# A change to a kernel

A Trainium2 kernel in raw Bass. Each change is traced through the code before it is run; then its result is given, and at the end why.

## The inputs

From the reference program:

~~~python
D_MODEL = 1024
BATCH = 1
SEQ = 256
DEPTH = 2
RET_HEADS = 8
RET_DK = 64
RET_DV = D_MODEL // RET_HEADS
RET_CHUNK = 128
RET_ROPE_BASE = 10000.0
ATT_HD = 64
ATT_HEADS = D_MODEL // ATT_HD
ATT_KV_HEADS = 4
WINDOW = 128
ATT_BLOCK = 128
ROPE_DIMS = ATT_HD // 4
ROPE_THETA = 500000.0
PEER_HEADS = 8
PEER_NKEYS = 128
PEER_EXPERTS = PEER_NKEYS * PEER_NKEYS
PEER_QDIM = 256
PEER_TOPK = 16
PEER_CHUNK = 128
EPS = 1e-6
NEG_INF = -1e30
kernel_name = "hybrid_retention_swa_peer_adaln"
_drawn_inputs = setup_inputs
def setup_inputs(seed: int = 0) -> dict:
    key = jax.random.key(seed)
    ks = jax.random.split(key, 18)
    D = D_MODEL
    in_w = 2 * RET_HEADS * RET_DK + 2 * RET_HEADS * RET_DV + ATT_HEADS * ATT_HD + 2 * ATT_KV_HEADS * ATT_HD + 2 * D
    nrm = jax.random.normal
    x = nrm(ks[0], (BATCH, SEQ, D), jnp.float32)
    c = nrm(ks[1], (BATCH, D), jnp.float32)
    positions = (jnp.arange(SEQ, dtype=jnp.int32)[None, :]
                 + jax.random.randint(ks[2], (BATCH, 1), 0, 1024, dtype=jnp.int32))
    ada_w = nrm(ks[3], (DEPTH, D, 6 * D), jnp.float32) * (0.2 * D ** -0.5)
    ada_b = nrm(ks[4], (DEPTH, 6 * D), jnp.float32) * 0.1
    norm1_g = 1.0 + 0.05 * nrm(ks[5], (DEPTH, D), jnp.float32)
    norm2_g = 1.0 + 0.05 * nrm(ks[6], (DEPTH, D), jnp.float32)
    w_in = nrm(ks[7], (DEPTH, D, in_w), jnp.float32) * D ** -0.5
    ret_gn_g = 1.0 + 0.05 * nrm(ks[8], (DEPTH, RET_HEADS * RET_DV), jnp.float32)
    sinks = 0.5 * nrm(ks[9], (DEPTH, ATT_HEADS), jnp.float32)
    w_out = nrm(ks[10], (DEPTH, D, D), jnp.float32) * D ** -0.5
    peer_wq = nrm(ks[11], (DEPTH, D, PEER_HEADS * PEER_QDIM), jnp.float32) * D ** -0.5
    peer_k1 = nrm(ks[12], (DEPTH, PEER_HEADS, PEER_NKEYS, PEER_QDIM // 2), jnp.float32) * (PEER_QDIM // 2) ** -0.5
    peer_k2 = nrm(ks[13], (DEPTH, PEER_HEADS, PEER_NKEYS, PEER_QDIM // 2), jnp.float32) * (PEER_QDIM // 2) ** -0.5
    peer_u = nrm(ks[14], (DEPTH, PEER_EXPERTS, D), jnp.float32) * D ** -0.5
    peer_v = nrm(ks[15], (DEPTH, PEER_EXPERTS, D), jnp.float32) * PEER_HEADS ** -0.5
    final_g = 1.0 + 0.05 * nrm(ks[16], (D,), jnp.float32)
    return {"x": x, "c": c, "positions": positions, "ada_w": ada_w, "ada_b": ada_b,
            "norm1_g": norm1_g, "norm2_g": norm2_g, "w_in": w_in, "ret_gn_g": ret_gn_g,
            "sinks": sinks, "w_out": w_out, "peer_wq": peer_wq, "peer_k1": peer_k1,
            "peer_k2": peer_k2, "peer_u": peer_u, "peer_v": peer_v, "final_g": final_g}
def setup_inputs(seed=0):
    import zlib
    import numpy as np
    out = dict(_drawn_inputs(seed))
    spreads = {}
    factors = {'norm1_g': 5.647, 'norm2_g': 5.557, 'ret_gn_g': 8.0, 'sinks': 32.762}
    for name, (base, spread) in spreads.items():
        noise = np.random.default_rng([zlib.crc32(name.encode()), seed]).standard_normal(out[name].shape)
        drawn = base * np.exp(spread * noise) if base else spread * noise
        out[name] = __import__('jax').numpy.asarray(drawn.astype(out[name].dtype))
    for name, factor in factors.items():
        out[name] = (out[name] * factor).astype(out[name].dtype)
    return out
~~~

## The kernel

This version passes the check below. Parts that the changes do not touch are left out, as marked.

~~~python
from contextlib import ExitStack
import concourse.bass as bass
import concourse.mybir as mybir
import numpy as np
F32 = mybir.dt.float32
F32R = mybir.dt.float32r
F16 = mybir.dt.float16
I32 = mybir.dt.int32
U32 = mybir.dt.uint32
U16 = mybir.dt.uint16
ALU = mybir.AluOpType
ACT = mybir.ActivationFunctionType
AX_X = mybir.AxisListType.X
ds = bass.ds
P = 128
D = 1024
SEQ = 256
DEPTH = 2
EPS = 1e-6
KC = D // P
TB = SEQ // P
RH, RDK, RDV = 8, 64, 128
# ... lines 23 to 31 left out
C_RQ, C_RK, C_RV, C_AQ, C_AK, C_AV, C_GB, C_GA, C_RG = 0, 4, 8, 16, 24, 26, 28, 36, 44
V_HALF = 512
N_WIN = 52
# ... lines 35 to 38 left out
B_WOUT = B_WIN + N_WIN
B_WQ = B_WOUT + N_WOUT
B_U = B_WQ + N_WQ
B_V = B_U + N_U
N_TOKEN = C_AQ - C_RV + C_GB - C_AV
# ... lines 44 to 49 stand in the diff
SUMS_AT = 2
PAIR_AT = 5
RING = 4
LONG = 12
N_MOD = 6 * KC
SH1, SC1, G1, SH2, SC2, G2 = range(0, N_MOD, KC)
MOD_FIRST = 2 * KC
MOD_GROUP = 4
# ... lines 58 to 67 stand in the diff
MOD_L = (MOD_FIRST, MOD_FIRST + MOD_WIN[0] + len(MOD_V_AT[0]))
assert MOD_L[1] + MOD_WIN[1] + len(MOD_V_AT[1]) == DEPTH * N_MOD
assert MOD_L[1] == N_MOD + 2 * KC and not MOD_WIN[0] % 2
V_COPIES = 5
# ... lines 72 to 134 left out
def wide(l, m):
    return l > 0 and (4 <= m < C_RV or C_AQ <= m < C_AV or C_GB <= m < GA_RAW)
def evicted(m):
    if m >= B_WQ:
        return E_WQ + m - B_WQ
    return m - (C_AQ - C_RV) * (m >= C_AQ) - (C_GB - C_AV) * (m >= C_GB)
# ... lines 141 to 168 left out
V_ADAB = 56
V_SINK = V_ADAB + DEPTH * N_MOD
V_C = V_SINK + DEPTH * AH
V_ALL = V_C + KC
# ... lines 173 to 181 left out
class Steps:
    def __init__(self, eng, sem):
        self.eng, self.sem, self.n, self.shift = eng, sem, 0, 0
    def done(self, ins):
        ins.then_inc(self.sem, 1)
        self.n += 1
        return self.n + self.shift
    def wait(self, value=None):
        self.eng.wait_ge(self.sem, self.n + self.shift if value is None else value)
    def link(self, ins):
        self.done(ins)
        self.wait()
# ... lines 194 to 200 left out
def build(nc, x, c, positions, consts, decay, mask, vectors, ada, win, wout, wq, keys, u, v, u_rows, out):
    ctx = ExitStack()
    with ctx:
# ... lines 204 to 210 left out
        h_hi, h_lo = h_both[:, 0], h_both[:, 1]
        raw = sb("raw", [P, RING, D])
        w_hi = sb("w_hi", [P, 2, D], F32R)
        w_lo = sb("w_lo", [P, 2, D], F32R)
# ... lines 215 to 222 left out
        vec = sb("vec", [P, V_ALL])
        mod = sb("mod", [P, DEPTH, N_MOD])
# ... lines 225 to 237 left out
        ps = ctx.enter_context(nc.psum_tensor("ps", [P, 8, 512], F32))
# ... lines 239 to 296 left out
        hi_ready, lo_ready, block_done, out_taken = map(sem, ("hi_ready", "lo_ready", "block_done", "out_taken"))
        small_in, vec_in, c_in, pos_in = map(sem, ("small_in", "vec_in", "c_in", "pos_in"))
        x_in = [sem(f"x_in{a}") for a in range(2)]
        act_step, vec_step, unit_step = map(sem, ("act_step", "vec_step", "unit_step"))
# ... lines 301 to 304 left out
        scale_made, cond_t_ready = sem("scale_made"), sem("cond_t_ready")
# ... lines 306 to 341 left out
        EV = E_ALL
        bank = lambda b: ps[:, b, :]
        E, M, Y = (0, 1), (2, 3), (4, 5, 6, 7)
# ... lines 345 to 350 left out
        def home(m):
            return (M if m < 2 or C_AQ <= m < C_AQ + 2 else E)[m % 2]
        block = ctx.enter_context(nc.Block())
        @block.sync
        def _(sp):
            def load(src, i, j, base, l):
                n = base + RING * i + j
                if isinstance(n, int) and n - RING in RAW:
                    sp.wait_ge(block_done, n - RING + 1)
# ... lines 360 to 369 left out
            def swap(l, g):
                c, half = (2 * g, RDK // 2) if g < 4 else (C_AQ + 2 * (g - 4), AHD // 8)
                ge(sp, rotated, N_ROT * l + g - 1)
                sp.wait_ge(out_taken, l * EV + evicted(c + 1) + 1)
                for at in (0, half, RDK, RDK + half):
                    to = at + half if at % RDK == 0 else at - half
                    sp.dma_start(rot_tmp[to:to + half, g % 2], pj[at:at + half, c:c + 2, :]).then_inc(swap_in[g % 2], 16)
            def mods_first(g, which):
                for a in range(2):
                    n = (SH1, SC1)[which] + 2 * g + a
                    s = MOD_GROUP * g + 2 * which + a
                    by_pe = which and g >= PE_GROUP
                    sp.dma_start(mod_first[:, s, :], ada[0, n]).then_inc(scale_in[g] if by_pe else mod_in0[s], 16)
            def win_first(j):
                load(lambda l, m: win[l, m], j // RING, j % RING, 0, 0)
# ... lines 385 to 387 left out
            for a in range(2):
                half = slice(a * KC // 2, (a + 1) * KC // 2)
                sp.dma_start(xT[:, half, :], x[:, half, :]).then_inc(x_in[a], 16)
# ... lines 391 to 409 stand in the diff
            for l in range(DEPTH):
                base = l * N_BLOCKS
                for q, (count, src) in enumerate(srcs):
# ... lines 413 to 417 left out
                    if q == 0:
                        if l:
                            for j in range(RING):
                                load(src, 0, j, base, l)
                            sp.wait_ge(block_done, l * N_BLOCKS)
                            sp.wait_ge(row_used, 2 * SP_STEPS * l)
                            for a in range(2):
# ... lines 425 to 432 stand in the diff
                                    for a in range(2):
                                        mod_load(MOD_FIRST + a)
                            load(src, m // RING, m % RING, base, l)
                            mods_behind(m)
                            if l == 0 and m == ANGLE_AT + 7:
                                sp.wait_ge(trig_made, 2)
                                sp.dma_start(trig_dram, words(W_TRIG, 4 * SEQ)).then_inc(trig_out, 16)
                            for g in range(N_ROT):
                                if m == (SWAP_BEHIND[l][g] if g < 4 else C_AQ + 2 * (g - 4) + 5):
                                    swap(l, g)
                        first = N_WIN // RING
# ... lines 444 to 484 left out
                    if q == 1:
                        sp.wait_ge(att_out, TB * (l + 1))
# ... lines 487 to 493 left out
        def _(pool):
            def pair_squares(q):
                for k in (0, 2, 4):
                    sq_wait(pool, q, k + 1)
                    nc.gpsimd.tensor_tensor(sq[:, k, :], sq[:, k, :], sq[:, k + 1, :], ALU.add).then_inc(sq_paired, 1)
# ... lines 499 to 530 left out
        def _(act):
            st = Steps(act, act_step)
            def round_hi(n, j):
                act.wait_ge(raw_in[j], (n - j) * (16 // RING) + 16)
                ge(act, block_done, n - 3 if isinstance(n, int) and n - 2 in RAW else n - 1)
                nc.scalar.copy(w_hi[:, j % 2, :], raw[:, j, :]).then_inc(hi_ready, covered(n))
            def take(n, dst, func, m):
                act.wait_ge(block_done, n + 1)
                nc.scalar.activation(dst, bank(home(m))[:, 0:SEQ], func).then_inc(out_taken, 1)
# ... lines 540 to 542 left out
            nc.scalar.activation(cond_t[:], vec[:, V_C:V_C + KC], ACT.Sigmoid).then_inc(sig_c, 1)
# ... lines 544 to 567 left out
            def root(q):
                act.wait_ge(ssq_ready, q + 1)
                nc.scalar.activation(rs[:, 0, :], bank(E[1])[:, 0:SEQ], ACT.Abs_reciprocal_sqrt, bias=eps,
                                     scale=1.0 / D).then_inc(root_ready, 1)
            def norm(q, sh, n):
                l = q // 2
                if q:
                    for a, b in LIFT_ORDER:
                        if a is not None:
                            lift(q, a)
                        if b is not None:
                            square_x(q, b)
                        if a == 3:
                            round_hi(n + 3, (n + 3) % RING)
                else:
# ... lines 583 to 597 stand in the diff
                act.wait_ge(angles, 2 * a + 2)
# ... lines 599 to 611 stand in the diff
                    act.wait_ge(block_done, l * N_BLOCKS + C_GB)
                    nc.scalar.copy(vtok[:, :, D:VW], bank(M[1]).rearrange("p (t n) -> p t n", t=TB)).then_inc(v_copied, 1)
                def copy_ret(g):
                    if l == 0 and g == 0:
# ... lines 616 to 621 left out
                def square(g):
                    act.wait_ge(gn_mean, 4 * l + g + 1)
                    for i in range(4 * g, 4 * g + 4):
                        nc.scalar.activation(junk, ro_tok[:, i, :], ACT.Square, bias=moment[:, 1, i:i + 1],
                                             accum_out=moment[:, 2, i:i + 1]).then_inc(gn_sq, 1)
                        act.wait_ge(gn_sq, TB * RH * l + i + 1)
# ... lines 628 to 643 left out
                def exps(b, g):
                    w = P * (b + 1)
                    sm = small[:, b]
                    if g == 0:
                        act.wait_ge(att_max, TB * l + b + 1)
# ... lines 649 to 653 left out
                def copy_p(b, g):
                    act.wait_ge(att_turned, 12 * l + 4 * b + g + 1)
                    if b == 0:
                        o = p_t[0][:, 4 * g:4 * g + 4, 0, :]
                        i_ = bank(M[g % 2]).rearrange("p (h n) -> p h n", h=4)
                    else:
                        o = p_t[1][:, 2 * g:2 * g + 2, :, :]
                        i_ = bank(M[g % 2]).rearrange("p (h k n) -> p h k n", h=2, k=2)
                    nc.scalar.copy(o, i_).then_inc(att_copied, 1)
                def merged_hi(g):
                    act.wait_ge(merged, 4 * l + g + 1)
                    o = h_hi[:, 2 * g:2 * g + 2, :] if g else p_hi[:]
# ... lines 666 to 677 stand in the diff
                        nc.scalar.copy(pj[:, m:m + 1, :], bank(home(m))[:, SEQ:2 * SEQ]).then_inc(wide_copied, 1)
                    elif not (C_RV <= m < C_AQ or C_AV <= m < C_GB):
                        if wide(l, m - 1):
                            act.wait_ge(out_taken, l * EV + evicted(m))
                        take(n, pj[:, m:m + 1, :], func, m)
                    if l == 0 and m == ANGLE_AT + 3:
                        turn_angles(1)
                    if m in (11, 15):
                        copy_v((m - 11) // 4)
# ... lines 687 to 711 left out
                    if m in (41, 42):
                        gb = pj[:, C_GB + 4 * (m - 41):C_GB + 4 * (m - 40), :]
                        act.wait_ge(out_taken, l * EV + evicted(GA_RAW))
# ... lines 715 to 720 left out
                act.wait_ge(block_done, l * N_BLOCKS + N_WIN)
# ... lines 722 to 733 left out
                def copy_scores(pair):
                    for g in (2 * pair, 2 * pair + 1):
                        act.wait_ge(score_ready, 8 * l + g + 1)
                        unit = PH * (g % 2) + 2 * pair
                        nc.scalar.copy(score[:, unit:unit + 2, :],
                                       bank(M[g % 2]).rearrange("p (a n) -> p a n", a=2)).then_inc(score_copied, 1)
                for m in range(N_WQ):
# ... lines 741 to 744 left out
                    if m >= N_WQ - KC:
                        k = m - (N_WQ - KC)
                        act.wait_ge(h_ready, KC * (2 * l + 2))
                        nc.scalar.activation(h_full[:, k, :], hf[:, k, 0:DENSE], ACT.Identity,
                                             bias=mod[:, l, SH2 + k:SH2 + k + 1]).then_inc(hfull_ready, 1)
# ... lines 750 to 756 left out
                def hot(b):
# ... lines 758 to 764 left out
                    st.wait()
# ... lines 766 to 776 left out
                for m in range(N_U):
# ... lines 778 to 799 left out
                    if m not in FIRST_U:
                        nc.scalar.activation(o, bank(E[m % 2])[:, 0:nd], ACT.Gelu).then_inc(out_taken, 1)
                    if m == 2:
                        copy_scores(3)
                    if m in (TOK_COPY_AT, TOK_COPY_AT + 1):
# ... lines 805 to 808 left out
                        nc.scalar.copy(h_own[TAIL, 512 * half:512 * (half + 1)], bank(M[half])[TAIL]).then_inc(tok_copied, 1)
# ... lines 810 to 814 left out
                def outputs(i, end=False):
                    for j in range(RING):
                        m = RING * i + j
                        n = l * N_BLOCKS + B_V + m
                        if j % 2 == 0 and not (end and j) and not (isinstance(m, int) and m < V_PLAIN):
                            act.wait_ge(block_done, n)
# ... lines 821 to 835 left out
        def _(dve):
            st = Steps(dve, vec_step)
            us = Steps(dve, unit_step)
            tt, ts, stt = nc.vector.tensor_tensor, nc.vector.tensor_scalar, nc.vector.scalar_tensor_tensor
            def low(n, j):
                dve.wait_ge(hi_ready, n + 1)
                tt(w_lo[:, j % 2, :], raw[:, j, :], w_hi[:, j % 2, :].bitcast(F32), ALU.subtract).then_inc(lo_ready, covered(n))
# ... lines 843 to 876 left out
            tt(cond[:], cond[:], sig, ALU.mult).then_inc(cond_ready, 1)
# ... lines 878 to 881 left out
            tt(cond_t[:], cond_t[:], vec[:, V_C:V_C + KC], ALU.mult).then_inc(cond_t_ready, 1)
# ... lines 883 to 894 left out
            def h_low(q, sh, k):
                dve.wait_ge(hhi_ready, KC * q + k + 1)
                stt(h_lo[:, k, :], hf[:, k, :], mod[:, q // 2, sh + k:sh + k + 1], h_hi[:, k, :].bitcast(F32),
                    ALU.add, ALU.subtract).then_inc(h_ready, 1)
            def first_mods(g):
                by_pe = g >= PE_GROUP
                mine = 2 if by_pe else MOD_GROUP
                at = MOD_GROUP * (g % 2)
                for j in range(mine):
                    dve.wait_ge(mod_in0[MOD_GROUP * g + j], 16)
                    row = mod_first[:, MOD_GROUP * g + j, :]
                    nc.vector.tensor_tensor_reduce(row, row, cond[:], 1.0, 0.0, ALU.mult, ALU.add,
                                                   mod_sum[:, at + j:at + j + 1]).then_inc(mod_used, MOD_GROUP // mine)
                dve.wait_ge(mod_used, MOD_GROUP * (g + 1))
                def both(row, first):
# ... lines 910 to 921 stand in the diff
            def scale_pair(q, n):
                dve.wait_ge(block_done, n + 2)
                dst = qt if q % 2 else pj
                tt(dst[:, 0:2, :], ps[:, M[0]:M[1] + 1, 0:SEQ], rstd.unsqueeze(1).broadcast_to([P, 2, SEQ]), ALU.mult)
                nc.vector.tensor_copy(lift_shift[:], ps[:, M[0]:M[1] + 1, SEQ]).then_inc(pair_scaled, 1)
            def norm(q, gain, sc, sh, n):
                l = q // 2
                if q:
                    for k in range(4, KC):
                        dve.wait_ge(x_ready, KC * (q - 1) + k + 1)
                        tt(sq[:, k, :], xT[:, k, :], xT[:, k, :], ALU.mult).then_inc(sq_own, 1)
                    for a in (2, 3):
                        low(n + a, (n + a) % RING)
                    rstd_chain(q)
                for k in range(KC):
                    if q == 0 and k % 2 == 0:
# ... lines 938 to 948 stand in the diff
                        h_low(q, sh, k - 1)
                if q:
                    h_low(q, sh, KC - 1)
            for l in range(DEPTH):
                norm(2 * l, V_N1 + KC * l, SC1, SH1, l * N_BLOCKS)
                if l:
                    dve.wait_ge(trig_in, 16 * l)
                def rotate(g):
                    a = 0 if g < 4 else 2
                    c = 2 * g if g < 4 else C_AQ + 2 * (g - 4)
# ... lines 959 to 966 left out
                    tt(rot_tmp[:, g % 2], rot_tmp[:, g % 2], sinb, ALU.mult).then_inc(sin_done, 1)
                    dve.wait_ge(sin_done, N_ROT * l + g + 1)
                    st.wait()
                    tt(x2, x2, rot_tmp[:, g % 2], ALU.add).then_inc(rotated, 1)
                def decayed(h):
# ... lines 972 to 974 left out
                    tt(ds_t[:, h, :], bank(4 + h % 2)[:, 0:DW], decay_t[:, h, :], ALU.mult).then_inc(ret_decayed, 1)
# ... lines 976 to 979 left out
                def norm_terms():
                    dve.wait_ge(gn_std, l + 1)
                    st.link(nc.vector.reciprocal(moment[:, 3, :], moment[:, 3, :]))
                    tt(moment[:, 0, :], moment[:, 1, :], moment[:, 3, :], ALU.mult).then_inc(gn_shift, 1)
# ... lines 984 to 994 left out
                def shift(b):
                    sm = small[:, b]
                    dve.wait_ge(att_masked, 8 * (TB * l + b + 1))
                    st.done(ts(sm[:, 1, :], sm[:, 0, :], -1.0, None, ALU.mult))
                    tt(sm[:, 3, :], sink, sm[:, 0, :], ALU.subtract).then_inc(att_max, 1)
                def probs(b, g):
# ... lines 1001 to 1003 left out
                    dve.wait_ge(att_exp, 4 * (TB * l + b) + g + 1)
# ... lines 1005 to 1009 left out
                def take_att(b):
                    dve.wait_ge(att_out, TB * l + b + 1)
                    dve.wait_ge(gates_in, 3 * l + 2)
                    for i in range(2):
                        tt(hf[:, 4 * i:4 * i + 4, P * b:P * (b + 1)],
                           bank((6 if b == 0 else 4) + i).rearrange("p (a t) -> p a t", a=4),
                           pj[:, C_GB + 4 * i:C_GB + 4 * i + 4, P * b:P * (b + 1)], ALU.mult).then_inc(att_taken, 1)
                def merge(g):
# ... lines 1018 to 1020 left out
                    dve.wait_ge(out_taken, l * EV + evicted(C_RG + 2 * g + 1) + 1)
# ... lines 1022 to 1026 left out
                    tt(h2, h2, r2, ALU.add).then_inc(merged, 1)
                def merged_lo(g):
# ... lines 1029 to 1031 left out
                    tt(lo2, hf[:, h2, :], hi2.bitcast(F32), ALU.subtract).then_inc(mlo_ready, 1)
                def mod_at(m):
                    if m in MOD_AT[l]:
                        k = MOD_AT[l].index(m)
                        dve.wait_ge(mod_in1[k % 2], 16 * (MOD_WIN[0] // 2 * l + k // 2 + 1))
                        mod_block(MOD_L[l] + k, (mod_ring_wq if m >= B_WQ + Q_FIRST else mod_ring1)[:, k % 2, :])
                def add_wide(m):
                    at = [j for j in range(N_WIN) if wide(l, j)].index(m)
                    dve.wait_ge(wide_copied, at + 1)
                    tt(pj[:, m, :], pj[:, m, :], bank(home(m))[:, 0:SEQ], ALU.add).then_inc(out_taken, 1)
                for m in range(N_WIN):
# ... lines 1043 to 1049 stand in the diff
                    if m in ROTATE_AT[l]:
                        rotate(ROTATE_AT[l].index(m))
                    at = m - RET_AT[l]
                    if at in (1, 3, 5, 7):
# ... lines 1054 to 1064 left out
                            masked((m - 29) // 4, 2 * ((m - 29) % 4) + j)
                    if m in (32, 36):
                        shift((m - 32) // 4)
                    if 34 <= m < 38:
# ... lines 1069 to 1076 stand in the diff
                        merged_lo(0)
                merged_lo(1)
                for k in range(N_WOUT - 1):
                    low(l * N_BLOCKS + B_WOUT + k + 1, (k + 1) % RING)
# ... lines 1081 to 1089 left out
                for k in range(KC):
                    if k < KC - 2:
                        dve.wait_ge(mix_done, 3 * l + k // 2 + 1)
                    else:
                        dve.wait_ge(block_done, l * N_BLOCKS + B_WQ)
                    stt(xT[:, k, :], bank(4 + k // 2)[:, SEQ * (k % 2):SEQ * (k % 2 + 1)],
                        mod[:, l, G1 + k:G1 + k + 1], xT[:, k, :], ALU.mult, ALU.add).then_inc(x_ready, 1)
# ... lines 1097 to 1242 left out
                for m in range(N_U):
# ... lines 1244 to 1257 left out
                    if m == N_U1:
# ... lines 1259 to 1261 left out
                        tt(gt, gt, sums.unsqueeze(2).broadcast_to([P, UNITS, TOPK]), ALU.mult).then_inc(gates_ready, 1)
                        dve.wait_ge(gates_ready, l + 1)
                        stage_weights()
                    if m == TURN_AT + 1:
# ... lines 1266 to 1268 left out
                        nc.vector.tensor_copy(rt[:, 1, :], bank(M[0])[:, 0:SEQ]).then_inc(choices_ready, 1)
# ... lines 1270 to 1290 left out
                def add_low(p):
                    dve.wait_ge(block_done, n0 + N_V - N_NARROW + p)
                    for k in (2 * p - 2, 2 * p - 1):
                        stt(xT[:, k, :], bank(YC[k])[:, nd:nd + SEQ], mod[:, l, G2 + k:G2 + k + 1], xT[:, k, :],
                            ALU.mult, ALU.add).then_inc(y_low, 1)
# ... lines 1296 to 1321 left out
                for k in range(KC):
                    if k < KC - 1:
                        dve.wait_ge(y_done, (KC - 1) * l + k + 1)
                    else:
                        dve.wait_ge(block_done, (l + 1) * N_BLOCKS)
                    to = xT[:, k, 0:nd]
                    stt(to, bank(YC[k])[:, 0:nd], mod[:, l, G2 + k:G2 + k + 1], to, ALU.mult, ALU.add).then_inc(x_ready, 1)
# ... lines 1329 to 1332 left out
        def _(pe):
            mm, turn = nc.tensor.matmul, nc.tensor.transpose
            def project(n, e, j, both=False, nd=SEQ, behind=2, to=None, then=None):
                s = j % 2
                pe.wait_ge(hi_ready, n + 1)
                if e is not None:
                    ge(pe, out_taken, e - behind + 1)
                full = bank(E[s] if to is None else to)
                o = full[:, 0:nd]
                for k in range(KC):
                    w = w_hi[:, s, P * k:P * (k + 1)]
                    if both:
                        mm(full.rearrange("p (a t) -> p a t", a=2), w, h_both[:, :, k, :], start=(k == 0), stop=False,
                           skip_group_check=True)
                    else:
                        mm(o, w, h_hi[:, k, 0:nd], start=(k == 0), stop=False)
                        mm(o, w, h_lo[:, k, 0:nd], start=False, stop=False)
                pe.wait_ge(lo_ready, n + 1)
                for k in range(KC):
                    last = mm(o, w_lo[:, s, P * k:P * (k + 1)], h_hi[:, k, 0:nd], start=False, stop=(k == KC - 1),
                              skip_group_check=both)
                if then:
                    last = then()
                last.then_inc(block_done, 1)
            def first_scales(g):
                if g == PE_GROUP:
                    pe.wait_ge(cond_t_ready, 1)
                pe.wait_ge(scale_in[g], 16 * 2)
                for a in range(2):
                    for k in range(KC):
# ... lines 1363 to 1386 stand in the diff
                pe.wait_ge(shift_ready, q)
                if q % 2 == 0:
                    pe.wait_ge(x_ready, KC * (q - 1) + M[1] + 1)
                for k in range(KC):
                    pe.wait_ge(lift_ready, KC * (q - 1) + k + 1)
                    for s in range(2):
                        last = mm(bank(M[s])[:, 0:LW], raw[:, s, P * k:P * (k + 1)], lifted[:, k, :], start=(k == 0),
                                  stop=(k == KC - 1))
                        if k == KC - 1:
                            last.then_inc(block_done, 1)
                    if k == SUMS_AT:
                        square_sums(q)
            def project_pair(q, n, e):
# ... lines 1400 to 1406 left out
                pe.wait_ge(hi_ready, n + 2)
                ge(pe, out_taken, e)
                pe.wait_ge(lo_ready, n + 1)
# ... lines 1410 to 1419 left out
                with_lo(0, KC - 1).then_inc(block_done, 1)
                pe.wait_ge(lo_ready, n + 2)
                for k in range(KC):
                    low_with_hi(1, k)
                with_lo(1, KC - 1).then_inc(block_done, 1)
            def add_half(j):
                return mm(bank(EU[j % 4])[:, 0:DENSE], ident_r, p_both[:, 1, j % 2, 0:DENSE], start=False, stop=True,
                          skip_group_check=True)
            def project_wide(l, m, j, after_wide=True):
                s, n = j % 2, l * N_BLOCKS + B_U + m
                pe.wait_ge(hi_ready, n + 1)
                pe.wait_ge(out_taken, l * EV + E_U + m - 2)
# ... lines 1432 to 1435 left out
                pe.wait_ge(lo_ready, n + 1)
                for k in range(KC):
                    last = mm(o[:, 0:DENSE], w_lo[:, s, P * k:P * (k + 1)], h_hi[:, k, 0:DENSE], start=False, stop=False,
                              skip_group_check=True)
# ... lines 1440 to 1442 left out
                last.then_inc(block_done, 1)
            def project_plain(l, m, behind=2, then=None):
# ... lines 1445 to 1447 left out
                pe.wait_ge(out_taken, l * EV + E_U + m - behind + 1)
# ... lines 1449 to 1453 left out
                last.then_inc(block_done, 1)
# ... lines 1455 to 1471 left out
            first_scales(PE_GROUP)
            for l in range(DEPTH):
                if l:
# ... lines 1475 to 1481 stand in the diff
                    o = [bank(b) for b in (M, E)[f]]
                    def part(t, c, w, h):
                        return mm(o[t], h[:, 2 * q + c, P * t:P * (t + 1)], w[:, s, V_HALF * c:V_HALF * (c + 1)],
                                  start=(q == 0 and c == 0 and w is w_hi and h is h_hi),
                                  stop=(q == 3 and c == 1 and w is w_lo))
                    pe.wait_ge(hi_ready, n + 1)
                    for t in range(TB):
                        if l and q == 0:
                            pe.wait_ge(out_taken, l * EV + (C_RV - 1 if f else 1) + t)
                        for c in range(2):
                            part(t, c, w_hi, h_hi)
                            part(t, c, w_hi, h_lo)
                    pe.wait_ge(lo_ready, n + 1)
# ... lines 1495 to 1497 left out
                    last.then_inc(block_done, 1)
                def project_av(m):
                    n = l * N_BLOCKS + m
                    s, r = m % 2, m - C_AV
                    def part(t, c, w, h):
                        return mm(bank(M[1])[:, SEQ * t:SEQ * (t + 1)], h[:, 4 * r + c, P * t:P * (t + 1)],
                                  w[:, s, SEQ * c:SEQ * (c + 1)],
                                  start=(r == 0 and c == 0 and t == 0 and w is w_hi and h is h_hi),
                                  stop=(r == 1 and c == 3 and w is w_lo), skip_group_check=True)
                    pe.wait_ge(hi_ready, n + 1)
# ... lines 1508 to 1513 left out
                    pe.wait_ge(lo_ready, n + 1)
# ... lines 1515 to 1517 left out
                    last.then_inc(block_done, 1)
# ... lines 1519 to 1568 left out
                def turn_p(b, g):
                    hs = 4 // (b + 1)
                    pe.wait_ge(att_prob, 4 * (TB * l + b) + (g * hs + hs - 1) // 4 + 1)
# ... lines 1572 to 1579 left out
                def att_sum(b):
                    pe.wait_ge(att_copied, 12 * l + 4 * b + 4 * (b + 1))
                    if b:
                        pe.wait_ge(att_masked, 8 * TB * (l + 1))
                    else:
                        pe.wait_ge(gn_scaled, 4 * (l + 1))
                    for h in range(AH):
                        kv = h // (AH // AKV)
                        o = ps[AHD * (h % 2):AHD * (h % 2 + 1), (4 if b else 6) + h // 8, P * (h // 2 % 4):P * (h // 2 % 4 + 1)]
                        for kb in range(b + 1):
# ... lines 1590 to 1596 stand in the diff
                        project_av(m)
# ... lines 1598 to 1604 stand in the diff
                    if at in (4, 6, 8, 10):
                        ret_sum((at - 4) // 2)
                    if 18 <= at < 22:
                        turn_ret(at - 18)
                    if 29 <= m < 37:
                        att_score((m - 29) // 4, (m - 29) % 4)
                    if 35 <= m < 39:
                        turn_p(0, m - 35)
# ... lines 1613 to 1620 stand in the diff
                    s = k % 2
                    begin, close = k == 0, k == N_WOUT - 1
                    pe.wait_ge(hi_ready, n + 1)
                    pe.wait_ge(mlo_ready, 4 * l + k // 2 + 1)
                    def part(m, which):
                        w = (w_hi, w_hi, w_lo)[which][:, s, P * m:P * (m + 1)]
                        hi, lo = (h_hi[:, k, :], h_lo[:, k, :]) if k >= 2 else (p_hi[:, k, :], p_lo[:, k, :])
                        return mm(bank(4 + m // 2)[:, SEQ * (m % 2):SEQ * (m % 2 + 1)], w, (hi, lo, hi)[which],
                                  start=begin and which == 0 and m % 2 == 0, stop=close and which == 2,
                                  skip_group_check=True)
                    if close:
                        pe.wait_ge(lo_ready, n + 1)
# ... lines 1633 to 1638 left out
                    else:
# ... lines 1640 to 1642 left out
                        pe.wait_ge(lo_ready, n + 1)
                        for m in range(KC):
                            last = part(m, 2)
                    last.then_inc(block_done, 1)
                pe.wait_ge(out_taken, l * EV + E_WIN)
                lifted_pair(2 * l + 1, l * N_BLOCKS + B_WQ)
                project_pair(2 * l + 1, l * N_BLOCKS + B_WQ + 2, l * EV + E_WQ)
                def scores(pair):
                    if pair == 0:
                        pe.wait_ge(keys_in, 16 * (l + 1))
                    pe.wait_ge(out_taken, l * EV + E_WQ + 4 * pair + 4)
# ... lines 1654 to 1725 left out
                def plain_y(m, n):
# ... lines 1727 to 1729 left out
                    for c in (2, 3, 4, 5, 6, 7, 0, 1):
                        if m == 0 and c == 0:
                            pe.wait_ge(out_taken, l * EV + E_U + N_U)
                        last = mm(bank(YC[c])[:, 0:nd], raw[:, m, P * c:P * (c + 1)], acts[:, m, 0:nd], start=(m == 0), stop=False,
                                  skip_group_check=True)
                    last.then_inc(block_done, 1)
                def outputs_y(i, blocks, first=False, last_ones=False):
                    for j in range(blocks):
# ... lines 1738 to 1742 left out
                        pe.wait_ge(hi_ready, n + 1)
# ... lines 1744 to 1746 left out
                        if p >= 0:
                            held = (2 * p - 2, 2 * p - 1) if p else ()
                            for which in range(3):
                                if which == 2:
                                    pe.wait_ge(lo_ready, n + 1)
# ... lines 1752 to 1758 left out
                        else:
                            for c in (2, 3, 4, 5, 6, 7, 0, 1):
                                both_y(j, c)
                            pe.wait_ge(lo_ready, n + 1)
                            for c in range(KC):
                                last = part_y(j, c, 2)
                        last.then_inc(block_done, 1)
                def sum_mixed():
                    pe.wait_ge(row_used, 2 * SP_STEPS * (l + 1))
                    for c in range(KC):
                        mm(bank(YC[c])[:, 2 * nd:2 * nd + N_SPARSE], mixed[:, P * c:P * (c + 1)], sel[0:SP_ROWS], start=False, stop=False,
                           skip_group_check=True)
# ... lines 1771 to 1778 left out
                pe.wait_ge(hi_ready, n + 1)
                pe.wait_ge(lo_ready, n + 1)
                q = 2 * l + 2
                for c in range(KC):
                    for which in range(3):
                        last = part_y(RING - 1, c, which)
                    last.then_inc(block_done if c == KC - 1 else y_done, 1)
# ... lines 1786 to 1808 left out
def kernel(x, c, positions, ada_w, ada_b, norm1_g, norm2_g, w_in, ret_gn_g, sinks, w_out,
# ... lines 1810 to 1812 left out
    arr = {k: np.asarray(a) for k, a in dict(
# ... lines 1814 to 1816 left out
    def blocks(w):
        l, d, n = w.shape
        return w.reshape(l, d // P, P, n // P, P).transpose(0, 3, 2, 1, 4).reshape(l, n // P, P, d)
    def cols(a):
        return a.reshape(-1, P).T
    con, decay, mask = constants()
    widths = dict(rq=512, rk=512, rv=1024, rg=1024, aq=1024, ak=256, av=256, ga=1024, gb=1024)
    at, start = {}, 0
    for name, w in widths.items():
        at[name] = np.arange(start, start + w)
        start += w
    heads = [h for a in (0, 8) for j in range(4) for h in (a + j, a + 4 + j)]
# ... lines 1829 to 1837 stand in the diff
    vec = np.concatenate([
        cols(arr["norm1_g"]), cols(arr["norm2_g"]), cols(arr["ret_gn_g"]), cols(arr["final_g"]), cols(arr["ada_b"]),
        np.broadcast_to(arr["sinks"].reshape(1, -1), (P, DEPTH * AH)), cols(arr["c"])], axis=1)
    ada = arr["ada_w"].transpose(0, 2, 1).reshape(DEPTH, N_MOD, P, D).copy()
    by_pe = slice(SC1 + 2 * PE_GROUP, SC1 + KC)
    ada[0, by_pe] = blocks(arr["ada_w"])[0, by_pe]
    ins = {
        "x": arr["x"].reshape(SEQ, KC, P).transpose(2, 1, 0),
        "c": arr["c"].reshape(D),
        "positions": arr["positions"].reshape(SEQ),
# ... lines 1848 to 1868 left out
~~~

## The check

Each version is built for the chip and then run in the instruction-level simulator with its race detector on. The run must end, and the outputs must be finite and agree with the reference within bounds. A version can fail by a data race, a semaphore race, a deadlock, NaN or inf, wrong values, a read of memory that it has not written, or a refusal by the build. The simulator fills memory that was never written with NaN and refuses most reads of bytes that still belong to an earlier tile.

## Change 1, to the kernel above

~~~diff
--- before.py
+++ after.py
@@ -44,6 +44,7 @@
 E_WIN = N_WIN - N_TOKEN
 E_WQ, E_U, E_ALL = E_WIN, E_WIN + N_WQ, E_WIN + N_WQ + N_U
 N_BLOCKS = B_V + N_V
+N_FIRST = 2 * KC
 LIFTED = {base + s for base in (B_WQ, N_BLOCKS, N_BLOCKS + B_WQ) for s in range(2)}
 LIFT_ORDER = ((0, 0), (1, 1), (None, 2), (None, 3), (2, None), (3, None), (4, None), (5, None), (6, None), (7, None))
 LW = SEQ + 1
@@ -58,10 +59,12 @@
 MOD_WQ = tuple(B_WQ + m for m in (1, 2, 3, 4, 5, 6, 8, 10, 12, 14))
 MOD_AT = ((16, 18, 19, 21, 23, 25, 27, 30, 31, 32, 33, 37, 38, 39, 40, 41, 42, 43, 44, 45, 47, 49, 51, 52, 53, 54) + MOD_WQ,
           (5, 7, 9, 11, 12, 13, 14, 16, 18, 19, 21, 23, 25, 27, 29, 30, 31, 32, 42, 43, 47, 49, 51, 52) + MOD_WQ[:8])
-ROTATE_AT = ((9, 10, 11, 12), (4, 6, 8, 10))
-SWAP_BEHIND = ((12, 12, 14, 15), (5, 7, 9, 11))
-RET_AT = (14, 10)
-ANGLE_AT = 13
+ROTATE_AT = ((17, 18, 19, 20), (4, 6, 8, 10))
+SWAP_BEHIND = ((18, 18, 20, 20), (5, 7, 9, 11))
+RET_AT = (20, 10)
+ANGLE_AT = 16
+ATT_SUM_AT = ((43, 44), (40, 43))
+TAKE_ATT_AT = ((45, 46), (44, 45))
 PE_GROUP = 3
 MOD_WIN = tuple(len(at) for at in MOD_AT)
 MOD_V_AT = ((86, 92, 98, 104, 110, 116) + tuple(N_U + m for m in (4, 10, 60, 119, 120, 124)), ())
@@ -391,19 +394,18 @@
             sp.dma_start(vec[:], vectors).then_inc(vec_in, 16)
             for which in range(2):
                 mods_first(0, which)
-            win_first(0)
+            for j in (0, 1):
+                win_first(j)
             mods_first(3, 1)
-            win_first(1)
-            for which in range(2):
-                mods_first(1, which)
-            win_first(2)
-            win_first(3)
-            for which in range(2):
-                mods_first(2, which)
-            win_first(4)
-            win_first(5)
+            for j in (2, 3):
+                win_first(j)
+            for g in (1, 2):
+                for which in range(2):
+                    mods_first(g, which)
+            for j in range(RING, 2 * RING):
+                win_first(j)
             mods_first(3, 0)
-            for j in (6, 7):
+            for j in range(2 * RING, N_FIRST):
                 win_first(j)
             srcs = [(N_WIN, lambda l, m: win[l, m]), (N_WOUT, lambda l, m: wout[l, m]),
                     (N_WQ, lambda l, m: wq[l, m]), (N_U, lambda l, m: u[l, m]), (N_V, lambda l, m: v[l, m])]
@@ -425,8 +427,8 @@
                                 mod_load(MOD_L[l] + a)
                             sp.wait_ge(trig_out, 16)
                             sp.dma_start(words(W_TRIG, 4 * SEQ), trig_dram).then_inc(trig_in, 16)
-                        for m in range(RING if l else KC, N_WIN):
-                            if m == (RING if l else KC + 2):
+                        for m in range(RING if l else N_FIRST, N_WIN):
+                            if m == (RING if l else N_FIRST + 2):
                                 sp.dma_start(words(W_DECAY, RH * DW), decay).then_inc(tables_in, 16)
                                 sp.dma_start(mask_t, mask).then_inc(tables_in, 16)
                                 if l == 0:
@@ -583,15 +585,15 @@
                     squares(q)
                 root(q)
                 for k in range(KC):
-                    if q == 0 and k % 2 == 0:
-                        round_hi(k, k % RING)
+                    if q == 0:
+                        round_hi(2 * k, 2 * k % RING)
                     if q and k == PAIR_AT + 1:
                         take_pair(q, qt if q % 2 else pj)
                     act.wait_ge(scaled_x, KC * q + k + 1)
                     nc.scalar.activation(h_hi[:, k, :], hf[:, k, :], ACT.Identity, bias=mod[:, l, sh + k:sh + k + 1]
                                          ).then_inc(hhi_ready, 1)
-                    if q == 0 and k % 2:
-                        round_hi(k, k % RING)
+                    if q == 0:
+                        round_hi(2 * k + 1, (2 * k + 1) % RING)
                     if q == 0 and k == 1:
                         turn_angles(0)
             def turn_angles(a):
@@ -599,13 +601,13 @@
                 nc.scalar.activation(words(W_TRIG + 2 * a * SEQ, 2 * SEQ), tw[a][:, 0:2, :].rearrange("p a t -> p (a t)"),
                                      ACT.Sin).then_inc(trig_made, 1)
             def take_eight(n, dst):
-                act.wait_ge(block_done, n + KC)
+                act.wait_ge(block_done, n + N_FIRST)
                 for a in range(KC // 2):
                     nc.scalar.copy(dst[:, 2 * a:2 * a + 2, :], bank(4 + a).rearrange("p (a t) -> p a t", a=2)).then_inc(out_taken, 2)
             for l in range(DEPTH):
                 norm(2 * l, SH1, l * N_BLOCKS)
                 def copy_v(f):
-                    act.wait_ge(block_done, l * N_BLOCKS + C_RV + 4 * (f + 1))
+                    act.wait_ge(block_done, l * N_BLOCKS + C_RV + 4 * (f + 1) if l else N_FIRST - 1)
                     for t in range(TB):
                         nc.scalar.copy(vtok[:, t, V_HALF * f:V_HALF * (f + 1)], bank((M, E)[f][t])).then_inc(v_copied, 1)
                 def copy_av():
@@ -666,12 +668,14 @@
                     nc.scalar.copy(o, hf[:, 2 * g:2 * g + 2, :]).then_inc(mhi_ready, 1)
                 for m in range(N_WIN):
                     n = l * N_BLOCKS + m
-                    if m >= (2 if l else KC - 2):
+                    if m >= (2 if l else N_FIRST - 2):
                         round_hi(n + 2, (m + 2) % RING)
                     func = ACT.Copy if m < GA_RAW else ACT.Sigmoid if m < C_RG else ACT.Silu
-                    if l == 0 and m == KC - 1:
+                    if l == 0 and m == N_FIRST - 1:
+                        for f in range(2):
+                            copy_v(f)
                         take_eight(0, pj[:, 0:KC, :])
-                    if m < (2 if l else KC):
+                    if m < (2 if l else N_FIRST):
                         continue
                     if wide(l, m):
                         act.wait_ge(block_done, n + 1)
@@ -910,12 +914,12 @@
                     return row[:, first:first + 2 * KC].rearrange("p (w k) -> p w k", w=2)[:, 0:mine // 2, 2 * g:2 * g + 2]
                 st.done(tt(both(mod[:, 0, :], SH1), mod_sum[:, at:at + mine].rearrange("p (w k) -> p w k", k=2),
                            both(vec, V_ADAB + SH1), ALU.add))
-                if by_pe:
-                    n = SC1 + 2 * g
-                    dve.wait_ge(scale_made, g - PE_GROUP + 1)
-                    st.done(tt(mod[:, 0, n:n + 2], bank(2 + g - PE_GROUP)[:, 0:2], vec[:, V_ADAB + n:V_ADAB + n + 2], ALU.add))
                 st.wait()
                 gains(0, V_N1, SC1, 2 * g, 2 * g + 2)
+            def take_scales(g):
+                n = SC1 + 2 * g
+                dve.wait_ge(scale_made, g - PE_GROUP + 1)
+                st.link(tt(mod[:, 0, n:n + 2], bank(2 + g - PE_GROUP)[:, 0:2], vec[:, V_ADAB + n:V_ADAB + n + 2], ALU.add))
             def shifts(q):
                 sh = SH2 if q % 2 else SH1
                 nc.vector.tensor_copy(lifted[:, :, SEQ], mod[:, q // 2, sh:sh + KC]).then_inc(shift_ready, 1)
@@ -938,11 +942,13 @@
                         first_mods(k // 2)
                         if k == 0:
                             rstd_chain(q)
+                            take_scales(PE_GROUP)
                     scale(k).then_inc(scaled_x, 1)
                     if q == 0 and k % 2:
                         for a in (k - 1, k):
                             h_low(q, sh, a)
-                            low(a, a % RING)
+                            for b in (2 * a, 2 * a + 1):
+                                low(b, b % RING)
                     if q and k == PAIR_AT:
                         scale_pair(q, n)
                     if q and k:
@@ -1043,7 +1049,7 @@
                     n = l * N_BLOCKS + m
                     if m and wide(l, m - 1):
                         add_wide(m - 1)
-                    if m >= (3 if l else KC - 1):
+                    if m >= (3 if l else N_FIRST - 1):
                         low(n + 1, (m + 1) % RING)
                     if l == 0 and m in (ANGLE_AT, ANGLE_AT + 1):
                         angle(1, m - ANGLE_AT)
@@ -1069,8 +1075,8 @@
                         probs(0, m - 34)
                     if 38 <= m < 42:
                         probs(1, m - 38)
-                    if m in (44, 45):
-                        take_att(m - 44)
+                    if m in TAKE_ATT_AT[l]:
+                        take_att(TAKE_ATT_AT[l].index(m))
                     if m in (46, 48, 50):
                         merge((m - 46) // 2)
                     if m == 47:
@@ -1363,24 +1369,31 @@
                         last = mm(bank(2 + g - PE_GROUP)[:, a:a + 1], mod_first[:, MOD_GROUP * g + 2 + a, P * k:P * (k + 1)],
                                   cond_t[:, k:k + 1], start=(k == 0), stop=(k == KC - 1))
                 last.then_inc(scale_made, 1)
-            def project_eight():
+            def project_first():
                 for k in range(KC):
-                    s = k % 2
-                    def part(m, w, h):
-                        return mm(bank(4 + m // 2)[:, SEQ * (m % 2):SEQ * (m % 2 + 1)], w[:, s, P * m:P * (m + 1)], h[:, k, :],
-                                  start=(k == 0 and m % 2 == 0 and w is w_hi and h is h_hi),
-                                  stop=(k == KC - 1 and w is w_lo), skip_group_check=True)
-                    pe.wait_ge(hi_ready, k + 1)
+                    def values(w, h, start=False, stop=False):
+                        for t in range(TB):
+                            for c in range(2):
+                                last = mm(bank((M, E)[c][t]), h[:, k, P * t:P * (t + 1)], w[:, 0, V_HALF * c:V_HALF * (c + 1)],
+                                          start=start, stop=stop)
+                        return last
+                    def heads(w, h, start=False, stop=False):
+                        for m in range(KC):
+                            last = mm(bank(4 + m // 2)[:, SEQ * (m % 2):SEQ * (m % 2 + 1)], w[:, 1, P * m:P * (m + 1)], h[:, k, :],
+                                      start=start and m % 2 == 0, stop=stop, skip_group_check=True)
+                        return last
+                    pe.wait_ge(hi_ready, 2 * k + 1)
                     pe.wait_ge(hhi_ready, k + 1)
-                    for m in range(KC):
-                        part(m, w_hi, h_hi)
+                    values(w_hi, h_hi, start=k == 0)
+                    pe.wait_ge(hi_ready, 2 * k + 2)
+                    heads(w_hi, h_hi, start=k == 0)
                     pe.wait_ge(h_ready, k + 1)
-                    for m in range(KC):
-                        part(m, w_hi, h_lo)
-                    pe.wait_ge(lo_ready, k + 1)
-                    for m in range(KC):
-                        last = part(m, w_lo, h_hi)
-                    last.then_inc(block_done, 1)
+                    values(w_hi, h_lo)
+                    heads(w_hi, h_lo)
+                    pe.wait_ge(lo_ready, 2 * k + 1)
+                    values(w_lo, h_hi, stop=k == KC - 1).then_inc(block_done, 1)
+                    pe.wait_ge(lo_ready, 2 * k + 2)
+                    heads(w_lo, h_hi, stop=k == KC - 1).then_inc(block_done, 1)
             def lifted_pair(q, n):
                 for s in range(2):
                     pe.wait_ge(raw_in[s], n * (16 // RING) + 16)
@@ -1475,7 +1488,7 @@
                     lifted_pair(2 * l, l * N_BLOCKS)
                     project_pair(2 * l, l * N_BLOCKS + 2, l * EV)
                 else:
-                    project_eight()
+                    project_first()
                 def project_v(m):
                     n = l * N_BLOCKS + m
                     s, f, q = m % 2, (m - C_RV) // 4, (m - C_RV) % 4
@@ -1590,7 +1603,7 @@
                             last = mm(o, vtok[:, kb, D + AHD * kv:D + AHD * (kv + 1)], p_t[b][:, h, kb, :],
                                       start=(kb == 0), stop=(kb == b))
                     last.then_inc(att_out, 1)
-                for m in range(4 if l else KC, N_WIN):
+                for m in range(4 if l else N_FIRST, N_WIN):
                     if C_RV <= m < C_AQ:
                         project_v(m)
                     elif C_AV <= m < C_GB:
@@ -1598,7 +1611,7 @@
                     else:
                         if C_AQ <= m < C_AQ + 4:
                             pe.wait_ge(v_copied, V_COPIES * l + m - C_AQ + 1)
-                        project(l * N_BLOCKS + m, l * EV + evicted(m) if m >= 4 else None, m % RING, wide(l, m), to=home(m))
+                        project(l * N_BLOCKS + m, l * EV + evicted(m) if m >= (4 if l else C_AQ + 4) else None, m % RING, wide(l, m), to=home(m))
                     at = m - RET_AT[l]
                     if at in (0, 2, 4, 6):
                         ret_score(at // 2)
@@ -1613,8 +1626,8 @@
                     if 39 <= m < 43:
                         turn_p(1, 2 * (m - 39))
                         turn_p(1, 2 * (m - 39) + 1)
-                    if m in (40, 43):
-                        att_sum((m - 40) // 3)
+                    if m in ATT_SUM_AT[l]:
+                        att_sum(ATT_SUM_AT[l].index(m))
                 pe.wait_ge(att_taken, 4 * (l + 1))
                 for k in range(N_WOUT):
                     n = l * N_BLOCKS + B_WOUT + k
@@ -1829,9 +1842,10 @@
     at["aq"] = at["aq"].reshape(AH, AHD)[heads].reshape(-1)
     order = np.concatenate([at[n] for n in ("rq", "rk", "rv", "aq", "ak", "av", "gb", "ga", "rg")])
     win = blocks(arr["w_in"][:, :, order])
-    win[0, :KC] = arr["w_in"][0][:, order[:D]].reshape(KC, P, D)
     rv, av = (arr["w_in"][:, :, at[n]] for n in ("rv", "av"))
     win[:, C_RV:C_AQ] = rv.reshape(DEPTH, 4, 2, P, 2, V_HALF).transpose(0, 4, 1, 3, 2, 5).reshape(DEPTH, C_AQ - C_RV, P, D)
+    win[0, 0:N_FIRST:2] = rv[0].reshape(KC, P, D)
+    win[0, 1:N_FIRST:2] = arr["w_in"][0][:, order[:D]].reshape(KC, P, D)
     win[:, C_AV:C_GB] = av.reshape(DEPTH, 2, 4, P, SEQ).transpose(0, 1, 3, 2, 4).reshape(DEPTH, C_GB - C_AV, P, D)
     keys = np.stack([arr["peer_k1"], arr["peer_k2"]], axis=2)
     u5 = arr["peer_u"].reshape(DEPTH, NKEYS, NKEYS, KC, P)
~~~

### Trace

1. Hunks in order.
- Constants: `N_FIRST = 16`; layer 0 values of `ROTATE_AT`, `SWAP_BEHIND`, `RET_AT`, `ANGLE_AT` move later; `ATT_SUM_AT` and `TAKE_ATT_AT` are new.
- Sync queue: order of the first loads; 16 blocks precede the general loop; tables load at m = 18.
- ACT: two `round_hi` per k; `take_eight` and both `copy_v` at m = 15.
- DVE: `take_scales` split out of `first_mods`; two `low` per a; the loop's `low` from m = 15; `take_att` indexed.
- PE: `project_first` writes banks 0 to 3 (values) and 4 to 7 (heads); loop from 16; eviction wait from m = 20; `att_sum` indexed.
- Host: even layer 0 blocks hold rv rows, odd ones the rq/rk rows.

2. Host layout. `rv[0].reshape(KC, P, D)` puts rows 128k to 128k+127 in block 2k, and `order[:D]` (512 + 512 columns) goes to block 2k+1. Both assignments come after the general `win[:, C_RV:C_AQ]`, which fills 8 to 15, so layer 0 blocks 0 to 15 end as the new ones and layer 1 is untouched. Block 2k lies in slot 0 and 2k+1 in slot 1, as `w[:, 0, ...]` and `w[:, 1, ...]` read them.

3. Arithmetic of `values`: h chunk k (128 tokens) times w rows of chunk k, 512 columns, into `bank((M, E)[c][t])`. `copy_v(f)` reads `bank((M, E)[f][t])` into `vtok[:, t, V_HALF * f:...]`, so they match. Each of the four banks is filled by its own 512-column group, started at k = 0 and stopped by the `w_lo` pass at k = 7. `heads` packs two groups per bank and starts only even m; the Trainium skill's PSUM page allows this, since the odd group finds its bits clear and overwrites.

4. Does `values` overwrite the scale product in bank 2 before it is read? `first_scales(3)` writes `bank(2)[:, 0:2]`. `take_scales` waits `scale_made` 1 and `link` waits for completion; only then comes `scale(0)`, then `scaled_x` 1, ACT's `hhi_ready` 1, and PE's `pe.wait_ge(hhi_ready, k + 1)`. Ordered. `root` reads bank 1 before `root_ready`, ahead of the same chain. `gains` for g = 3 comes later on DVE, after the link.

5. Do the 16 blocks deadlock? k = 0: ACT rounds 0, writes h_hi[0], rounds 1. DVE scales 0 and 1, then `h_low(0)`, `low(0)`, `low(1)`. PE finishes blocks 0 and 1, `block_done` 2. ACT's `round_hi(2)` waits 1 and `round_hi(3)` waits 2; both come. DVE's `h_low(1)` needs hhi 2, behind `round_hi(2)`, which needs only `low(0)`. Closed.

6. A middle trip: k = 3, blocks 6 and 7. `round_hi(6)` waits `block_done` 5, needing `low(4)`; DVE issues `low(4)`, `low(5)` before `h_low(3)`. The last trip, k = 7, has `round_hi(14)` waiting for 13, given by `low(12)` before `h_low(7)`. `low(n)` writes a `w_lo` slot whose previous reader is block n-2; `hi_ready` n+1 follows the wait for `block_done` n-1, so that block has ended.

7. Loads. The full guard in `load` is left out. If a raw slot waits for its `low`, load 4 needs `low(0)` and load 15 needs `low(11)` at k = 5. `mods_first(3, 0)` sits before load 8, so `first_mods(3)` at k = 6 receives its rows. No circle.

8. Hand-over. ACT at m = 14 rounds 16 (waits 15), at m = 15 rounds 17 (waits 16). The precedence in `copy_v` gives 15 for layer 0: the `values` increment at k = 7 is the fifteenth. `take_eight` waits 16 and adds 8 to `out_taken`. Then `continue`, so the later `m in (11, 15)` does not repeat the copies. `v_copied` remains 5 per layer with `copy_av`.

9. Is an eviction wait missing for m = 16 to 19, where `e` is None? Their banks are M[0], M[1], E[0], E[1]; `v_copied` waits of 1, 2, 3, 4 match the order of `copy_v`. At m = 20, e = 12 and PE waits 11, which includes block 18, the last user of E[0]. Banks 4 to 7 were emptied by then (8 of those 11). Closed.

10. Rotations. SP at m = 18 swaps 0 and 1, needing `out_taken` 4; this follows `take_eight`, whose blocks and whose `round_hi(17)` are already loaded. Swap 2 at m = 20 needs `rotated` 1, swap 3 needs 2: DVE rotates at 17 and 18. DVE at 19 needs raw 20, loaded before swap 2. DVE at 20 needs raw 21, behind swap 3, which needs only the rotation at 18. `turn_angles(1)` on ACT at 19 needs the DVE angles of 16 and 17; SP waits for `trig_made` 2 only after load 23.

11. Tables and mods. DVE's first `MOD_AT` entry is 16, and SP issues the first two `mod_load` at the start of m = 18. SP gets there after load 17, so DVE's wait closes unless `mods_behind(17)` waits for that same use. Its body is left out; a circle there cannot be settled.

12. Retention beside attention. `ret_score` is at m = 20 to 26, `decayed` at 21 to 27, `ret_sum` at 24 to 30, while `att_score` starts at 29, now before `ret_sum(3)`. Its banks are left out. If it takes 4 and 5, does it race with the DVE read of the last decays? PE's project(29) waits `lo_ready` 30, from `low(29)` at DVE m = 28, behind the decays of m = 27 in DVE's strict FIFO. That orders the PSUM reads. Aliasing between `ds_t` and attention buffers is not visible.

13. Attention sums. Layer 0 `turn_ret` ends at m = 41; `att_sum(0)` at 43 waits `gn_scaled` 4. ACT can reach m = 43, since `round_hi(45)` needs `block_done` 44, given by PE before the sum. `take_att` at DVE 45 and 46 follows the sums at 43 and 44, and `take_att(1)` stands ahead of `merge(0)` in the same trip. Layer 1 keeps its old positions.

14. Weighing: all printed counts close. The riskiest new access is `values` into banks 0 to 3, closed before by the `hhi_ready` wait and after by `v_copied`. The remaining risk is a deadlock or alias in the left-out mod and retention lines. The forecast is a pass.

Verdict before the run: it passes the check (chance of passing: 73 in 100).

### Result

The version passed the check.

## Why change 1 passed

A near version failed with a data race:

~~~text
PsumBankConflict: PSUM bank conflict (core 0): DVE READ(ps) and the earlier PE WRITE(ps) both use PSUM bank 2, partitions 0-31, and nothing orders them: the earlier instruction is PE instruction #229 and engine DVE is only synchronized with PE instructions through #204.
Prior Instruction I-11166 :  PE Matmult wait:S[lo_ready]>=11 out=[dt.float32@ps_set+1024:[[4096, 128], [1, 512]]] in=[dt.float32r@w_lo_set:[[2048, 128], [1, 512]], dt.float32r@h_both_set+1280:[[4096, 128], [1, 128]]] start_tensor_calc=False stop_tensor_calc=False tile_size=(128, 128) tile_position=(0, 0) 
[cut]
~~~

From that version to this one:

~~~diff
--- before.py
+++ after.py
@@ -61,8 +61,9 @@
           (5, 7, 9, 11, 12, 13, 14, 16, 18, 19, 21, 23, 25, 27, 29, 30, 31, 32, 42, 43, 47, 49, 51, 52) + MOD_WQ[:8])
 ROTATE_AT = ((17, 18, 19, 20), (4, 6, 8, 10))
-SWAP_BEHIND = ((19, 19, 22, 23), (5, 7, 9, 11))
-RET_AT = (19, 10)
+SWAP_BEHIND = ((18, 18, 20, 20), (5, 7, 9, 11))
+RET_AT = (20, 10)
 ANGLE_AT = 16
-ATT_SUM_AT = ((41, 43), (40, 43))
+ATT_SUM_AT = ((43, 44), (40, 43))
+TAKE_ATT_AT = ((45, 46), (44, 45))
 PE_GROUP = 3
 MOD_WIN = tuple(len(at) for at in MOD_AT)
@@ -914,10 +915,10 @@
                 st.done(tt(both(mod[:, 0, :], SH1), mod_sum[:, at:at + mine].rearrange("p (w k) -> p w k", k=2),
                            both(vec, V_ADAB + SH1), ALU.add))
-                if by_pe:
-                    n = SC1 + 2 * g
-                    dve.wait_ge(scale_made, g - PE_GROUP + 1)
-                    st.done(tt(mod[:, 0, n:n + 2], bank(2 + g - PE_GROUP)[:, 0:2], vec[:, V_ADAB + n:V_ADAB + n + 2], ALU.add))
                 st.wait()
                 gains(0, V_N1, SC1, 2 * g, 2 * g + 2)
+            def take_scales(g):
+                n = SC1 + 2 * g
+                dve.wait_ge(scale_made, g - PE_GROUP + 1)
+                st.link(tt(mod[:, 0, n:n + 2], bank(2 + g - PE_GROUP)[:, 0:2], vec[:, V_ADAB + n:V_ADAB + n + 2], ALU.add))
             def shifts(q):
                 sh = SH2 if q % 2 else SH1
@@ -942,4 +943,5 @@
                         if k == 0:
                             rstd_chain(q)
+                            take_scales(PE_GROUP)
                     scale(k).then_inc(scaled_x, 1)
                     if q == 0 and k % 2:
@@ -1074,6 +1076,6 @@
                     if 38 <= m < 42:
                         probs(1, m - 38)
-                    if m in (44, 45):
-                        take_att(m - 44)
+                    if m in TAKE_ATT_AT[l]:
+                        take_att(TAKE_ATT_AT[l].index(m))
                     if m in (46, 48, 50):
                         merge((m - 46) // 2)
~~~

The easiest place to break was PSUM bank 2. `first_scales(PE_GROUP)` leaves the scale product in `bank(2)[:, 0:2]`, and `project_first` writes `values` into that bank from k = 0. The new `take_scales(PE_GROUP)` reads it in DVE's k = 0 trip before `scale(0)`. `st.link` waits for completion; then `scaled_x` 1 lets ACT raise `hhi_ready` 1, on which PE waits before its first `values`.

The near version kept the read inside `first_mods(3)`, reached at k = 6. Its message names that hazard: DVE READ of bank 2 against a PE Matmult waiting `lo_ready`>=11, which is 2k+1 at k = 5, output at +1024 floats (bank 2), `h_both` at +1280 (chunk 5). DVE was synchronized with PE only through #204, the write was #229. By then `values` with `start` at k = 0 had also overwritten the product, so wrong scales are likely (not run).

The deciding rule, from the message and the PSUM skill page, is that two engines' accesses to one bank and quadrant must be ordered. The code adds that the read must precede the overwrite. In the kernel before the change, `project_eight` wrote only banks 4 to 7, so the late read was safe.

On a chip. No chip run of this version is shown, and a pass in the simulator leaves that open.

The trace in hindsight. The forecast was right. Step 4 decided it, following `scale_made`, the link, `scaled_x` and `hhi_ready` to the first `values`. Step 5 errs: "`round_hi(2)`, which needs only `low(0)`"; `block_done` 1 also needs `hi_ready` 2 and `h_ready` 1, both issued earlier. Step 10 errs: "swap 3, which needs only the rotation at 18"; it also waits `out_taken` 8, which `take_eight` supplies. Steps 7, 11 and 12 met left-out lines; the pass settles their deadlock doubts and shows no checked alias in the simulator.

To carry over. When a change makes matmuls use a PSUM bank that still holds an earlier result, follow the semaphores from that result's reader to the first new write, and check that the read is placed before it.
